# A change to a kernel

A Trainium2 kernel in raw Bass. Each change is traced through the code before it is run; then its result is given, and at the end why.

## The inputs

From the reference program:

~~~python
D_MODEL = 1024
BATCH = 1
SEQ = 256
DEPTH = 1
N_MEM = 256
ATTN_HEADS = 8
HEAD_DIM = 64
D_ATTN = ATTN_HEADS * HEAD_DIM
D_CONV = D_MODEL - D_ATTN
CONV_WIDTH = 31
Q_BLOCK = 128
MEM_HEADS = 4
MEM_HEAD_DIM = D_MODEL // MEM_HEADS
N_GROUPS = 4
EXPERTS_PER_GROUP = 8
N_EXPERTS = N_GROUPS * EXPERTS_PER_GROUP
TOP_K_IN_GROUP = 2
D_EXPERT = D_MODEL // 2
EPS = 1e-6
OFF_Q = 0
OFF_K = OFF_Q + D_ATTN
OFF_V = OFF_K + D_ATTN
OFF_F = OFF_V + D_ATTN
OFF_C = OFF_F + ATTN_HEADS
D_IN = OFF_C + 2 * D_CONV
HG_HEADS = 8
HG_DK = 128
HG_DV = 128
HG_WIDTH = HG_HEADS * HG_DK
HG_VWIDTH = HG_HEADS * HG_DV
HG_CHUNK = 64
NSA_HEADS = 16
NSA_KV = 4
NSA_GROUP = NSA_HEADS // NSA_KV
NSA_DH = 64
NSA_WIDTH = NSA_HEADS * NSA_DH
NSA_KVW = NSA_KV * NSA_DH
CMP_LEN = 32
CMP_STRIDE = 16
CMP_HIDDEN = 256
SEL_BLOCK = 64
SEL_TOPK = 16
WINDOW = 512
Q_BLOCK_2 = 64
ROPE_THETA = 500000.0
ROPE_DIM = NSA_DH // 4
D_FF = 4 * D_MODEL
PLE_DIM = 256
NEG = -1e30
N_IN = int(sum(IN_SIZES))
def setup_inputs(seed=0):
    out = dict(first_inputs(seed))
    for name, value in second_inputs(seed + 1).items():
        if name != "x":
            out[name + "_2"] = value
    return out
def setup_inputs(seed=0):
    import zlib
    import numpy as np
    out = dict(_drawn_inputs(seed))
    spreads = {}
    factors = {'b_dw': 2.804,
     'conv_ln_b': 3.82,
     'norm_mem_g': 4.055,
     'mem_norm_g': 4.771,
     'b_route_group': 21.56,
     'b_route_expert': 36.922,
     'cmp_pe_k_2': 8.0,
     'b_glu': 2.862,
     'norm_ffn_g': 8.0}
    for name, (base, spread) in spreads.items():
        noise = np.random.default_rng([zlib.crc32(name.encode()), seed]).standard_normal(out[name].shape)
        drawn = base * np.exp(spread * noise) if base else spread * noise
        out[name] = jnp.asarray(drawn.astype(out[name].dtype))
    for name, factor in factors.items():
        out[name] = (out[name] * factor).astype(out[name].dtype)
    return out
~~~

## The kernel

This version passes the check below. Parts that the changes do not touch are left out, as marked.

~~~python
from contextlib import ExitStack
import numpy as np
import concourse.bass as bass
from concourse import mybir
F32 = mybir.dt.float32
F32R = mybir.dt.float32r
I32 = mybir.dt.int32
U32 = mybir.dt.uint32
BF16 = mybir.dt.bfloat16
ALU = mybir.AluOpType
ACT = mybir.ActivationFunctionType
AX = mybir.AxisListType
P = 128
T, D = 256, 1024
TT, KT = T // P, D // P
EPS = 1e-6
BIG = 1e30
HEADS, HEAD_DIM = 8, 64
# ... lines 19 to 21 left out
MEM_HEADS, MEM_DIM = 4, 256
# ... lines 23 to 32 left out
HG_HEADS, CHUNK = 8, 64
NSA_HEADS, NSA_KV, NSA_DH = 16, 4, 64
# ... lines 35 to 37 left out
ROPE_DIM, ROPE_THETA = 16, 500000.0
D_FF = 4 * D
BANKS = 8
SLOT = 4096
PAGE = 2048
# ... lines 43 to 53 left out
    cols, parts = {}, []
# ... lines 55 to 65 left out
    half = ROPE_DIM // 2
    inv = (ROPE_THETA ** (-np.arange(half) * 2.0 / ROPE_DIM)).astype(np.float32)
# ... lines 68 to 85 left out
BY_COLUMNS = ("conv_g", "conv_a")
# ... lines 87 to 116 left out
    parts = [by_partition(by_name[w][r:r + k * P, c:c + n], k) for _, w, r, k, c, n in first + second]
    parts = [a.reshape(P, KT, 2, 256).transpose(0, 2, 1, 3) if unit[0] in BY_COLUMNS else a for a, unit in zip(parts, first + second)]
    parts = [a.reshape(P, KT, 2, 4, 64).transpose(0, 1, 3, 2, 4) if unit[0] in ("nq0", "nq1") else a for a, unit in zip(parts, first + second)]
    parts = [a.reshape(-1) for a in parts]
# ... lines 121 to 127 left out
    parts = [inputs["w_in"][0][:, f0:f0 + HEADS],
             np.concatenate([inputs["w_route_group"][0], experts], 1),
             inputs["w_in_2"][0][:, 6656:6656 + 3 * NSA_HEADS]]
    return np.ascontiguousarray(np.concatenate([by_partition(w, KT)[0] for w in parts], 1))
def two_blocks_kernel(nc, d, const_cols, out):
    ctx = ExitStack()
    with ctx:
# ... lines 135 to 138 left out
        ring = sb("ring", [P, 6 * SLOT])
# ... lines 140 to 153 left out
        def sem(name):
            if name not in sems:
                sems[name] = ctx.enter_context(nc.semaphore(name))
            return sems[name]
        for b in range(BANKS):
            sem(f"bank_filled{b}"), sem(f"bank_drained{b}")
        def page(i, start=0, size=PAGE):
            if i < 12:
                return arena[:, i * PAGE + start:i * PAGE + start + size]
            at = 3 * SLOT + (i - 12) * PAGE
            return ring[:, at + start:at + start + size]
        def parts(i):
            return parts_of_page[12 + i if i < 12 else i - 6][:, :]
        def grid(flat, a):
            return flat.rearrange("p (a b) -> p a b", a=a)
# ... lines 169 to 172 left out
        param_col, at = {}, 0
# ... lines 174 to 184 left out
        xT = grid(page(2), KT)
# ... lines 186 to 214 left out
        scores_diag, scores_cross = page(8), page(9, 0, 1024)
        scores_block = page(9, 512, HG_HEADS * TT * BLOCK).rearrange("p (h t q) -> p h t q", h=HG_HEADS, t=TT)
        factor_diag, factor_row = page(9, 0, 256), page(9, 1664, 256)
        hv, hg = grid(page(10), TT), grid(page(11), TT)
        gnorm = page(9, 1024, 128)
        w_gates = page(9, 1152, KT * 48).rearrange("p (k n) -> p k n", k=KT)
        sel_gates = grid(small[:, 352:352 + 96], TT)
        nq, nq_rot = grid(page(12), TT), grid(page(13), TT)
        nkv = ring[:, 3 * SLOT + 2 * PAGE:3 * SLOT + 2 * PAGE + TT * 1536].rearrange("p (t n) -> p t n", t=TT)
        mix_a, mix_b = grid(page(16), TT), grid(page(10), TT)
# ... lines 225 to 229 left out
        cmp_pT = page(13, 0, 1024).rearrange("p (t g q) -> p t g q", t=TT, g=NSA_KV)
# ... lines 231 to 250 left out
        proj_high, proj_rest = [grid(parts(n), KT) for n in (17, 1)]
# ... lines 252 to 264 left out
        for name, _, _, k, _, n in first_units + second_units:
# ... lines 266 to 294 left out
        pair_stages = {"out": ["out0", "out1"], "mem_o": ["mem_o0", "mem_o1"],
                       "branch_a": ["branch_a0", "branch_a1"], "branch_b": ["branch_b0", "branch_b1"],
                       "out2": ["out2_0", "out2_1"], "ple_gate": ["ple_gate0", "ple_gate1"]}
# ... lines 298 to 305 stand in the diff
        merged_high, merged_rest = [grid(parts(n), KT) for n in (14, 15)]
        last_high, last_rest = [grid(parts(n), KT) for n in (5, 16)]
# ... lines 308 to 313 left out
        for n, (name, _, slot, _, _) in enumerate(units):
# ... lines 315 to 358 left out
        def filled_by(eng, name):
            n = fills[name]
            eng.wait_ge(sem(f"bank_filled{n % BANKS}"), n // BANKS + 1)
            return ps[:, n % BANKS, :]
        def drained_by(eng, *names):
            for name in names:
                n = fills[name]
                eng.wait_ge(sem(f"bank_drained{n % BANKS}"), n // BANKS + 1)
        blocks1 = [dict(name=f"fa{t}", t=t, nk=P * (t + 1), n=t, scale=HEAD_DIM ** -0.5, heads=HEAD_OF,
                        p=page(9 + t, 0, HEADS * P * (t + 1)).rearrange("p (h k) -> p h k", h=HEADS),
                        pt=(page(9, 1024, 1024) if t == 0 else page(1)).rearrange("p (n q) -> p n q", q=P),
# ... lines 370 to 375 stand in the diff
                for branch, (kT, v0) in enumerate(((ksT, 768), (kwT, 1280))):
# ... lines 377 to 384 stand in the diff
                        out=f"y_bT{t}{half}", bias=False))
        def split_half(name, h):
            _, slot, k, n = unit_at[name]
# ... lines 388 to 394 left out
        half_of = lambda t: slice(t * P, t * P + P)
        pair_count = {stage: 4 * n for n, stage in enumerate(pair_stages)}
        turned_count = {"catT": 0, "crossO": 2, "mix2T": 6, "y_aT": 10, "y_bT": 14, "mergedT": 18, "pleT": 22}
# ... lines 398 to 408 left out
        def block_stats(blk):
            return [stat(64 + 24 * blk["n"] + 8 * j, 8) for j in range(3)]
        with nc.Block() as block:
            @block.tensor
            def _(pe):
# ... lines 414 to 433 left out
                def use(name):
                    _, slot, k, n = unit_at[name]
# ... lines 436 to 608 left out
                    tiles = HEADS * blk["nk"] // P
# ... lines 610 to 622 left out
                            mm = nc.tensor.matmul(bank[:, h * 64:h * 64 + 64], blk["pt"][:, n * nj + j, :], blk["v"](h, j),
                                                  start=j == 0, stop=j == nj - 1)
                    close_bank(mm, f"{blk['name']}O")
                def turn_scaled_probs(blk):
                    pe.wait_ge(sem("probs_scaled"), blk["n"] - 1)
                    nj = blk["nk"] // P
                    flat = blk["p"].rearrange("p h (j k) -> p (h j) k", k=P)
                    for f in range(HEADS * nj // 4):
                        name = f"{blk['name']}T{f}"
                        bank = open_bank(name)
                        for j in range(4):
                            mm = nc.tensor.transpose(bank[:, j * P:j * P + P], flat[:, 4 * f + j, :], ident)
                        close_bank(mm, name)
                def compressed_values(t, half):
                    o = by_out[t, half] = open_bank(f"y_bT{t}{half}", hold=True)
                    for i in range(4):
                        for u in range(2):
                            g = 2 * half + u
                            nc.tensor.matmul(o[64 * u:64 * u + 64, i * P:i * P + P], cmp_v[:, g, 64 * i:64 * i + 64], cmp_pT[:, t, g, :],
                                             start=i == 0, stop=False)
                def add_values(blk):
                    nj = blk["nk"] // P
                    o = by_out[blk["t"], blk["half"]]
                    drained_by(pe, *[f"{blk['name']}T{f}" for f in range(HEADS * nj // 4)])
                    probs = blk["pt"].rearrange("p (h j) q -> p h j q", j=nj)
                    for j in range(nj):
                        for u in range(2):
                            mm = nc.tensor.matmul(o[64 * u:64 * u + 64, :], blk["v"](u, j), probs[:, 4 * u:4 * u + 4, j, :],
                                                  start=False, stop=blk["branch"] == 1 and j == nj - 1)
                    if blk["branch"] == 1:
                        close_bank(mm, blk["out"])
# ... lines 654 to 918 left out
                        pe.wait_ge(sem("turned_high_ready"), turned_count["mix2T"] + 2 * h + 2)
# ... lines 920 to 924 left out
                        product(1, h, w_high["proj"][h], proj_rest).then_inc(sem("first_high_used" if h else "proj_half_used"), 1)
# ... lines 926 to 975 left out
                        pe.wait_ge(sem("xT_ready"), 1)
# ... lines 977 to 1019 left out
                drained_by(pe, *[f"{u}{t}" for u in ("nq0", "nq1", "kv0") for t in range(TT)])
# ... lines 1021 to 1027 left out
                drained_by(pe, "kcT0", "kcT1", "vcT0", "vcT1")
                w = [use("cmp_k"), use("cmp_v")]
                bank = open_bank("cmp_hid")
                for j in range(CMP_LEN // 2):
                    for kv in range(2):
                        mm = nc.tensor.matmul(bank[64 * kv:64 * kv + 4 * N_CMP, 0:CMP_HIDDEN], windows[:, kv, j // 8, :, j % 8], w[kv][:, j, :],
                                              start=j == 0, stop=j == CMP_LEN // 2 - 1)
# ... lines 1035 to 1042 stand in the diff
                    mm = nc.tensor.transpose(bank[:, c * P:c * P + P], cmp_hid[:, c * P:c * P + P], ident)
# ... lines 1044 to 1046 left out
                drained_by(pe, "cmp_hidT")
# ... lines 1048 to 1054 left out
                for g in range(NSA_KV):
                    for c in range(2):
# ... lines 1057 to 1062 stand in the diff
                    for i in range(NSA_HEADS // 2):
                        mm = nc.tensor.matmul(bank[:, 2 * i * N_CMP:2 * (i + 1) * N_CMP], nqT[:, i, t * P:t * P + P],
# ... lines 1065 to 1072 stand in the diff
                    for g in range(NSA_KV):
# ... lines 1074 to 1106 stand in the diff
                half_turned("mlpT", 0)
                feature_pair(["up0"], xT, lambda: normed_half("mlpT", 1, 6), lambda: half_turned("mlpT", 1))
# ... lines 1109 to 1164 left out
            def _(dve):
                V = nc.vector
                def step(ins, name="dve_step", wait=True):
                    counted(dve, ins, name, wait)
                def drain(ins, fill, wait=False):
                    drains(dve, ins, fill, wait)
                def wide(ap, shape):
                    return ap.to_broadcast(shape)
# ... lines 1173 to 1179 left out
                def normalize(src, dst, k, name):
                    sums, inv = stat(k, 2), stat(k + 2, 2)
# ... lines 1182 to 1224 left out
                    step(V.tensor_scalar(top, top, -blk["scale"], None, ALU.mult), "max_ready")
                def probs_turned(blk):
                    flat = blk["pt"]
                    for f in range(1, HEADS * blk["nk"] // P // 4, 2):
                        bank = filled_by(dve, f"{blk['name']}T{f}")
                        drain(V.tensor_copy(flat[:, 4 * f:4 * f + 4, :], grid(bank, 4)), f"{blk['name']}T{f}")
                def split_rest(stage, u, h):
                    if u < len(split_stages[stage]):
                        name = split_stages[stage][u]
                        dve.wait_ge(sem(f"{stage}_high_ready"), 2 * u + h + 1)
                        step(V.tensor_tensor(rest_half(name, h), split_half(name, h), w_high[stage][h].bitcast(F32), ALU.subtract),
                             f"{stage}_rest_ready", wait=False)
                def pair_rest(stage, c, h):
                    name = pair_stages[stage][c]
                    dve.wait_ge(sem("pair_high_ready"), pair_count[stage] + 2 * c + h + 1)
                    step(V.tensor_tensor(rest_half(name, h), split_half(name, h), pair_high[stage][2 * c + h].bitcast(F32), ALU.subtract),
                         "pair_rest_ready", wait=False)
# ... lines 1242 to 1245 left out
                        dve.wait_ge(sem("turned_high_ready"), turned_count[tag] + 2 * t + f + 1)
# ... lines 1247 to 1252 left out
                def inverse_sums(blk):
                    dve.wait_ge(sem("probs_ready"), blk["n"] + 1)
                    _, sums, inv = block_stats(blk)
                    step(V.reciprocal(inv, sums))
# ... lines 1257 to 1283 left out
                            dve.wait_ge(sem("dve_step"), counts["dve_step"] - len(blocks) + 1)
# ... lines 1285 to 1380 left out
                    dve.wait_ge(sem("turned_high_ready"), turned_count["catT"] + h + 1)
# ... lines 1382 to 1417 left out
                    dve.wait_ge(sem("turned_high_ready"), turned_count["crossO"] + f + 1)
# ... lines 1419 to 1557 left out
                        dve.wait_ge(sem("turned_high_ready"), turned_count["mix2T"] + 2 * f + t + 1)
# ... lines 1559 to 1620 left out
                for h in range(HG_HEADS):
                    step(V.tensor_scalar(hb[:, h * T:h * T + T], hb[:, h * T:h * T + T], rest[:, h:h + 1], lb[:, h:h + 1], ALU.mult, ALU.add),
# ... lines 1623 to 1637 stand in the diff
                            bank = filled_by(dve, f"level{n}_{f}")
                            drain(V.tensor_copy(scores_cross[:, f * 512:f * 512 + 512], bank), f"level{n}_{f}")
                        return
                    if n <= len(IN_BLOCK):
# ... lines 1642 to 1644 left out
                        if n == 0:
                            drain(V.tensor_tensor(dst, bank, wide(mask, [P, HG_HEADS * TT, BLOCK]), ALU.mult), "level0", wait=True)
                        else:
                            drain(V.copy_predicated(dst, wide(mask.bitcast(U32), [P, HG_HEADS * TT, BLOCK]), bank), f"level{n}", wait=True)
                        return
                    for f in range(4):
# ... lines 1651 to 1656 left out
                        drain(ins, f"level{n}_{f}", wait=True)
# ... lines 1658 to 1664 left out
                def rotate(src, dst, n):
                    for t in range(TT):
# ... lines 1667 to 1674 left out
                        step(V.tensor_tensor(a[2], x2, cos, ALU.mult), wait=False)
# ... lines 1676 to 1681 stand in the diff
                    b, e = halves(hb), halves(hx[n % 2])
                    mid = wide(b[:, :, 0, L - 1:L], [P, n_blocks, L])
                    if L >= CHUNK:
                        step(V.tensor_tensor(b[:, :, 1, :], b[:, :, 1, :], mid, ALU.add))
                    step(V.tensor_tensor(e[:, :, 0, :], mid, b[:, :, 0, :], ALU.subtract), wait=False)
# ... lines 1687 to 1689 left out
                        place_blocks()
# ... lines 1691 to 1705 stand in the diff
                rotate(nq, nq_rot, NSA_HEADS)
# ... lines 1707 to 1709 left out
                drained_by(dve, *[f"kv{c}{t}" for c in range(3) for t in range(TT)])
# ... lines 1711 to 1745 left out
                step(V.memset(page(9, 0, 1024), 0.0), wait=False)
# ... lines 1747 to 1753 stand in the diff
                for u in range(2):
# ... lines 1755 to 1757 left out
                for j in range(4):
                    bank = filled_by(dve, f"y_aT{j}")
# ... lines 1760 to 1771 stand in the diff
                    live = cmp_p[:, t, :, 0:N_CMP]
                    bank = filled_by(dve, f"cmpS{t}")
                    scored = bank[:, 0:NSA_HEADS * N_CMP].rearrange("p (c j u n) -> p c j u n", c=2, j=4, u=2)
                    for odd in range(2):
                        own = live.rearrange("p (c u j) n -> p c u j n", c=2, u=2)[:, :, odd]
                        ins = V.tensor_tensor(own, scored[:, :, :, odd], wide(bias[:, t, :].unsqueeze(1).unsqueeze(1), [P, 2, 4, N_CMP]), ALU.add)
# ... lines 1778 to 1783 stand in the diff
                    if h < 3:
# ... lines 1785 to 1838 stand in the diff
                                                stat(k + 2 * t + c, 1)))
                    if c == 0:
                        step(V.tensor_tensor(src[:, t, cut], src[:, t, cut], gain[:, cut], ALU.mult), wait=False)
                def add_normed(src, k, t, gain, done="dve_step", cuts=1):
# ... lines 1843 to 1846 left out
                    for c in range(cuts):
# ... lines 1848 to 1862 stand in the diff
                    for c in range(2):
                        drained_by(dve, f"out2_{c}{t}")
# ... lines 1865 to 1872 left out
                for c in range(8):
# ... lines 1874 to 1876 left out
                    for f in range(2):
                        if c:
                            split_rest("mlp", c, f)
                        drained_by(dve, f"up{c}{f}")
# ... lines 1881 to 1910 left out
            def _(act):
                S = nc.scalar
                def step(ins, name="act_step", wait=True):
                    counted(act, ins, name, wait)
                def drain(ins, fill, wait=False):
                    drains(act, ins, fill, wait)
# ... lines 1917 to 1937 left out
                def exponentials(blk):
                    act.wait_ge(sem("max_ready"), blk["n"] + 1)
                    top, sums, _ = block_stats(blk)
                    for h in range(HEADS):
                        ins = S.activation(blk["p"][:, h, :], blk["p"][:, h, :], ACT.Exp, bias=top[:, h:h + 1], scale=blk["scale"],
                                           accum_out=sums[:, h:h + 1])
                    step(ins, "probs_ready")
                def probs_turned(blk):
                    for f in range(0, HEADS * blk["nk"] // P // 4, 2):
                        bank = filled_by(act, f"{blk['name']}T{f}")
                        drain(S.copy(blk["pt"][:, 4 * f:4 * f + 4, :], grid(bank, 4)), f"{blk['name']}T{f}")
# ... lines 1949 to 1972 left out
                def pair_split(stage, c, h):
                    name = pair_stages[stage][c]
                    act.wait_ge(sem(f"weights_landed{unit_at[name][1]}"), landed_value[name])
                    step(S.copy(pair_high[stage][2 * c + h], split_half(name, h)), "pair_high_ready", wait=False)
                def half_high(tag, high, t):
                    for f in range(2):
                        bank = filled_by(act, f"{tag}{t}{f}")
                        step(S.copy(high[:, 4 * f:4 * f + 4, half_of(t)], grid(bank, 4)), "turned_high_ready", wait=False)
                def copy_out(fill, dst, func=ACT.Copy, scale=1.0):
                    bank = filled_by(act, fill)
                    drain(S.activation(dst, bank, func, scale=scale), fill)
# ... lines 1984 to 2142 left out
                drain(S.copy(factor_row, bank[:, 0:T]), "factor")
                for c in range(2):
                    split_high("proj", 3, c)
                    for f in range(2):
                        at = (4 * c + 2 * f) * T
                        drained_by(act, f"hq{c}{f}")
                        step(S.activation(hx[0][:, at:at + 512], hq[:, at:at + 512], ACT.Sigmoid), "hq_sigmoid", wait=False)
                for c in range(2):
                    split_high("proj", 4, c)
                    for f in range(2):
                        at = (4 * c + 2 * f) * T
                        drained_by(act, f"hf{c}{f}")
                        step(S.activation(hb[:, at:at + 512], hb[:, at:at + 512], ACT.Sigmoid), "hf_sigmoid", wait=False)
                def projection(u):
# ... lines 2157 to 2163 stand in the diff
                            copy_out(f"{name}{i}", hg[:, i, cut], ACT.Silu, row)
                        elif name[:2] == "nq":
# ... lines 2166 to 2174 stand in the diff
                for n in range(1, len(LEVELS) + 1):
# ... lines 2176 to 2181 left out
                    if n == 1:
                        bank = filled_by(act, "sel_gates")
# ... lines 2184 to 2189 stand in the diff
                projection(16)
                for key, dst, n in (("nqT", nqT, 4), ("nq_rotT", nq_rotT, 4), ("ksT", ksT, 1), ("kwT", kwT, 1)):
                    if key == "ksT":
                        root()
                    for f in range(n):
                        bank = filled_by(act, f"{key}{f}")
                        drain(S.copy(dst[:, 2 * f:2 * f + 2, :], grid(bank, 2)), f"{key}{f}")
# ... lines 2197 to 2203 left out
                drain(S.copy(cmp_hidT, grid(bank[:, 0:2 * P], 2)), "cmp_hidT")
                pair_split("branch_a", 0, 1)
# ... lines 2206 to 2248 stand in the diff
                    for c in range(2):
# ... lines 2250 to 2256 left out
                drained_by(act, "mlpT00", "mlpT01", "mlpT10", "mlpT11")
                step(S.copy(x_high, xT), "x_high_ready", wait=False)
# ... lines 2259 to 2296 left out
            def _(pool):
# ... lines 2298 to 2307 left out
                pool.dma_start(gnorm, d["hg_gnorm_2"][0].partition_broadcast(P)).then_inc(sem("gnorm_landed"), 16)
                pool.dma_start(w_gates, narrow("gates")).then_inc(sem("gates_landed"), 16)
                with nc.allow_non_contiguous_dma("small weights, read once"):
# ... lines 2311 to 2316 stand in the diff
                pool.dma_start(p_tok, d["p_2"][0, 0].rearrange("(t p) n -> p t n", p=P)).then_inc(sem("p_landed"), 16)
# ... lines 2318 to 2320 left out
            def _(sp):
# ... lines 2322 to 2450 left out
~~~

## The check

Each version is built for the chip and then run in the instruction-level simulator with its race detector on. The run must end, and the outputs must be finite and agree with the reference within bounds. A version can fail by a data race, a semaphore race, a deadlock, NaN or inf, wrong values, a read of memory that it has not written, or a refusal by the build. The simulator fills memory that was never written with NaN and refuses most reads of bytes that still belong to an earlier tile.

## Change 1, to the kernel above

~~~diff
--- before.py
+++ after.py
@@ -298,8 +298,8 @@
         pair_high = {"out": [grid(parts_of_page[n][:, :], KT // 2) for n in (24, 25, 10, 11)],
                      "mem_o": [grid(parts(n), KT // 2) for n in (2, 4, 3, 7)],
                      "branch_a": [grid(parts(n), KT // 2) for n in (17, 1, 3, 12)],
-                     "branch_b": [grid(parts(n), KT // 2) for n in (9, 3, 4, 5)],
-                     "out2": [grid(parts(n), KT // 2) for n in (6, 17, 13, 3)],
+                     "branch_b": [grid(parts(n), KT // 2) for n in (9, 3, 1, 17)],
+                     "out2": [grid(parts(n), KT // 2) for n in (6, 4, 13, 5)],
                      "ple_gate": [grid(parts(n), KT // 2) for n in (3, 14, 4, 15)]}
         y_a_high, y_a_rest = [grid(parts(n), KT) for n in (11, 2)]
         y_b_high, y_b_rest = [grid(parts(n), KT) for n in (2, 11)]
@@ -370,6 +370,8 @@
                         q=lambda h, t=t: qT1[64 * (h % 2):64 * (h % 2) + 64, h // 2, t * P:t * P + P],
                         k=lambda h, nk: kT1[64 * (h % 2):64 * (h % 2) + 64, h // 2, 0:nk],
                         v=lambda h, j: v1[:, j, h * 64:h * 64 + 64], bias=True) for t in range(TT)]
+        PROBS = [(6, 0), (6, 1024), (7, 0), (7, 1024), (17, 0), (6, 0), (7, 0), (6, 0)]
+        PROBS_T = [(8, 0), (8, 1024), (1, 0), (1, 1024), (8, 0), (12, 0), (8, 0), (12, 0)]
         blocks2 = []
         for t in range(TT):
             for half in range(2):
@@ -377,8 +379,8 @@
                     n = len(blocks2)
                     blocks2.append(dict(
                         name=f"nsa{branch}{t}{half}", t=t, nk=P * (t + 1), n=2 + n, scale=1.0, branch=branch, half=half, heads=range(HEADS),
-                        p=page((6, 7, 17)[n % 3], 0, HEADS * P * (t + 1)).rearrange("p (h k) -> p h k", h=HEADS),
-                        pt=page((8, 12)[n % 2], 0, HEADS * P * (t + 1)).rearrange("p (n q) -> p n q", q=P),
+                        p=page(*PROBS[n], HEADS * P * (t + 1)).rearrange("p (h k) -> p h k", h=HEADS),
+                        pt=page(*PROBS_T[n], HEADS * P * (t + 1)).rearrange("p (n q) -> p n q", q=P),
                         q=lambda h, t=t, half=half: nq_rotT[64 * (h // 4):64 * (h // 4) + 64, 4 * half + h % 4, t * P:t * P + P],
                         k=lambda h, nk, kT=kT, half=half: kT[64 * (h // 4):64 * (h // 4) + 64, half, 0:nk],
                         v=lambda u, j, v0=v0, half=half: nkv[:, j, v0 + (2 * half + u) * 64:v0 + (2 * half + u) * 64 + 64],
@@ -1035,8 +1037,8 @@
                 close_bank(mm, "cmp_hid")
                 unit_last_fill["cmp_k"] = unit_last_fill["cmp_v"] = "cmp_hid"
                 drained_by(pe, *[f"nq_rotT{j}" for j in range(4)], "ksT0", "kwT0")
-                scores(blocks2[0])
-                scores(blocks2[1])
+                for n in range(2):
+                    scores(blocks2[n])
                 drained_by(pe, "cmp_hid")
                 bank = open_bank("cmp_hidT")
                 for c in range(2):
@@ -1057,6 +1059,7 @@
                         mm = nc.tensor.matmul(bank[0:N_CMP, g * 64:g * 64 + 64], cmp_hidT[:, c, 64 + g * N_CMP:64 + g * N_CMP + N_CMP],
                                               cmp_wv2[:, c, :], start=c == 0, stop=c == 1)
                 close_bank(mm, "cmp_v")
+                scores(blocks2[2])
                 drained_by(pe, "cmp_kT", *[f"nqT{j}" for j in range(4)])
                 for t in range(TT):
                     bank = open_bank(f"cmpS{t}")
@@ -1065,8 +1068,12 @@
                                               cmp_kT[:, i // 4, :, :], start=True, stop=True)
                     close_bank(mm, f"cmpS{t}")
                 drained_by(pe, *[f"y_aT{j}" for j in range(4)])
-                for t in range(TT):
-                    split_tokens("branch_a", 0, t, {})
+                split_tokens("branch_a", 0, 0, {})
+                turn_scaled_probs(blocks2[0])
+                scores(blocks2[3])
+                split_tokens("branch_a", 0, 1, {})
+                turn_scaled_probs(blocks2[1])
+                scores(blocks2[4])
                 for t in range(TT):
                     pe.wait_ge(sem("cmp_probs_ready"), t + 1)
                     bank = open_bank(f"cmpT{t}")
@@ -1074,33 +1081,40 @@
                         mm = nc.tensor.transpose(bank[:, g * P:g * P + P],
                                                  cmp_p[:, t, 4 * g:4 * g + 4, :].rearrange("p h n -> p (h n)"), ident)
                     close_bank(mm, f"cmpT{t}")
-                scores(blocks2[2])
-                turn_scaled_probs(blocks2[0])
-                for t in range(TT):
-                    split_tokens("branch_a", 1, t, {})
+                split_tokens("branch_a", 1, 0, {})
                 drained_by(pe, "cmpT0", "cmpT1", "cmp_v")
-                for i in range(3, len(blocks2) + 2):
-                    if i < len(blocks2):
-                        scores(blocks2[i])
-                    if i - 2 < len(blocks2):
-                        turn_scaled_probs(blocks2[i - 2])
-                    blk = blocks2[i - 3]
-                    if blk["branch"] == 0:
-                        compressed_values(blk["t"], blk["half"])
-                    add_values(blk)
+                compressed_values(0, 0)
+                add_values(blocks2[0])
+                add_values(blocks2[1])
+                turn_scaled_probs(blocks2[2])
+                scores(blocks2[5])
+                split_tokens("branch_a", 1, 1, {})
+                turn_scaled_probs(blocks2[3])
+                compressed_values(0, 1)
+                add_values(blocks2[2])
+                add_values(blocks2[3])
+                scores(blocks2[6])
+                turn_scaled_probs(blocks2[4])
                 def merged(t):
                     pe.wait_ge(sem("merged_ready"), t + 1)
                     turn_half("mergedT", mix_a, t)
-                def merged_first():
-                    merged(0)
                 half_turned("y_bT", 0)
                 split_tokens("branch_b", 0, 0, {})
-                add_values(blocks2[-1])
+                compressed_values(1, 0)
+                add_values(blocks2[4])
+                turn_scaled_probs(blocks2[5])
+                scores(blocks2[7])
+                add_values(blocks2[5])
                 split_tokens("branch_b", 1, 0, {})
+                turn_scaled_probs(blocks2[6])
+                compressed_values(1, 1)
+                add_values(blocks2[6])
+                turn_scaled_probs(blocks2[7])
+                merged(0)
+                add_values(blocks2[7])
                 half_turned("y_bT", 1)
-                split_tokens("branch_b", 0, 1, {})
-                merged_first()
-                split_tokens("branch_b", 1, 1, {})
+                for c in range(2):
+                    split_tokens("branch_b", c, 1, {})
                 half_turned("mergedT", 0)
                 split_token_pair("out2", {(0, 1): lambda: merged(1), (1, 0): lambda: half_turned("mergedT", 1),
                                           (1, 1, 4): lambda: normed_half("mlpT", 0, 5)})
@@ -1623,15 +1637,13 @@
                          "forget2_ready", wait=False)
                 dve.wait_ge(sem("forget2_ready"), HG_HEADS)
                 step(V.tensor_scalar(hk, hb, -1.0, 1.0, ALU.mult, ALU.add), "level_ready")
-                step(V.tensor_tensor(xT, proj_high.bitcast(F32), proj_rest.bitcast(F32), ALU.add), "xT_ready", wait=False)
-                for h in range(2):
-                    split_rest("proj", 5, h)
-                step(V.memset(scores_diag, 0.0), wait=False)
+                split_rest("proj", 5, 0)
                 dve.wait_ge(sem("log_forget"), 1)
                 dve.wait_ge(sem("consts_landed"), 16 * 2)
                 for h in range(HG_HEADS):
                     step(V.tensor_tensor_scan(hb[:, h * T:h * T + T], const("chunk_reset"), hx[0][:, h * T:h * T + T], 0.0, ALU.mult, ALU.add),
                          wait=h == HG_HEADS - 1)
+                split_rest("proj", 5, 1)
                 def level_drains(n):
                     if n and LEVELS[n - 1] == P:
                         for f in range(2):
@@ -1676,6 +1688,16 @@
                         step(V.tensor_tensor(a[3], x1, sin, ALU.mult))
                         step(V.tensor_tensor(dv[:, :, 0:half], a[0], a[1], ALU.subtract), wait=False)
                         step(V.tensor_tensor(dv[:, :, half:ROPE_DIM], a[2], a[3], ALU.add), "rotated")
+                def beside_exponentials(n):
+                    if n == 1:
+                        step(V.tensor_tensor(xT, proj_high.bitcast(F32), proj_rest.bitcast(F32), ALU.add), "xT_ready", wait=False)
+                    if n in (2, 3):
+                        step(V.memset(scores_diag[:, 1024 * (n - 2):1024 * (n - 1)], 0.0), wait=False)
+                    if n in (4, 5):
+                        dve.wait_ge(sem("gnorm_landed"), 16)
+                        drained_by(dve, *[f"hg{c}{t}" for c in range(2) for t in range(TT)])
+                        g = grid(hg[:, n - 4, :], HG_HEADS)
+                        step(V.tensor_tensor(g, g, wide(gnorm.unsqueeze(1), [P, HG_HEADS, P]), ALU.mult), wait=False)
                 for n, L in enumerate(LEVELS, 1):
                     halves = lambda flat: flat.rearrange("p (n r l) -> p n r l", r=2, l=L)
                     n_blocks = HG_HEADS * T // (2 * L)
@@ -1691,15 +1713,10 @@
                     if n == len(LEVELS):
                         for h in range(2):
                             split_rest("proj", 5 + n, h)
+                    beside_exponentials(n)
                     dve.wait_ge(sem("decay_ready"), n)
                     step(V.tensor_tensor(e[:, :, 0, :], e[:, :, 0, :], halves(hk)[:, :, 0, :], ALU.mult), wait=False)
                     step(V.tensor_tensor(e[:, :, 1, :], e[:, :, 1, :], halves(hq)[:, :, 1, :], ALU.mult), "level_ready")
-                    if n == 4:
-                        dve.wait_ge(sem("gnorm_landed"), 16)
-                        drained_by(dve, *[f"hg{c}{t}" for c in range(2) for t in range(TT)])
-                        for t in range(TT):
-                            g = grid(hg[:, t, :], HG_HEADS)
-                            step(V.tensor_tensor(g, g, wide(gnorm.unsqueeze(1), [P, HG_HEADS, P]), ALU.mult), wait=False)
                     for h in range(2 if n < len(LEVELS) else 0):
                         split_rest("proj", 5 + n, h)
                 drained_by(dve, *[f"nq{c}{t}" for c in range(2) for t in range(TT)])
@@ -1747,7 +1764,6 @@
                 step(V.memset(cmp_kT, 0.0), wait=False)
                 pair_rest("branch_a", 0, 0)
                 softmax(blocks2[0])
-                pair_rest("branch_a", 0, 1)
                 softmax(blocks2[1])
                 bank = filled_by(dve, "cmp_kT")
                 by_pair = bank[:, 0:NSA_KV * N_CMP].rearrange("p (c u n) -> p c u n", c=2, u=2)
@@ -1760,12 +1776,25 @@
                     two = slice(2 * j, 2 * j + 2)
                     dve.wait_ge(sem("turned_high_ready"), turned_count["y_aT"] + j + 1)
                     drain(V.tensor_tensor(y_a_rest[:, two, :], grid(bank, 2), y_a_high[:, two, :].bitcast(F32), ALU.subtract), f"y_aT{j}")
-                def gate_branch_a(c):
-                    dve.wait_ge(sem("mix_gates_ready"), 2)
-                    for t in range(TT):
-                        bank = filled_by(dve, f"branch_a{c}{t}")
-                        m = mix_a[:, t, c * 512:c * 512 + 512]
-                        drain(V.tensor_tensor(m, m, bank, ALU.mult), f"branch_a{c}{t}")
+                pair_rest("branch_a", 0, 1)
+                softmax(blocks2[2])
+                def gated_inverse(blk):
+                    at = 16 * (blk["branch"] + 1) + 8 * blk["half"]
+                    _, _, inv = block_stats(blk)
+                    inverse_sums(blk)
+                    step(V.tensor_tensor(inv, inv, sel_gates[:, blk["t"], at:at + 8], ALU.mult), "gated_inverse_ready", wait=False)
+                def gate_branch_a(c, t):
+                    bank = filled_by(dve, f"branch_a{c}{t}")
+                    m = mix_a[:, t, c * 512:c * 512 + 512]
+                    drain(V.tensor_tensor(m, m, bank, ALU.mult), f"branch_a{c}{t}")
+                def output_rest_b(t, half_):
+                    four = slice(4 * half_, 4 * half_ + 4)
+                    bank = filled_by(dve, f"y_bT{t}{half_}")
+                    dve.wait_ge(sem("turned_high_ready"), turned_count["y_bT"] + 2 * t + half_ + 1)
+                    drain(V.tensor_tensor(y_b_rest[:, four, half_of(t)], grid(bank, 4), y_b_high[:, four, half_of(t)].bitcast(F32), ALU.subtract),
+                          f"y_bT{t}{half_}")
+                dve.wait_ge(sem("sel_gates_ready"), 1)
+                gated_inverse(blocks2[0])
                 seen, bias = grid(const("cmp_seen"), TT), grid(const("cmp_bias"), TT)
                 tops = [stat(0, 16), stat(16, 16)]
                 for t in range(TT):
@@ -1778,6 +1807,7 @@
                     drain(ins, f"cmpS{t}", wait=True)
                     step(V.tensor_reduce(tops[t], live, AX.X, ALU.max))
                     step(V.tensor_tensor(live, live, wide(tops[t].unsqueeze(2), [P, NSA_HEADS, N_CMP]), ALU.subtract), "cmp_shifted")
+                gated_inverse(blocks2[1])
                 bank = filled_by(dve, "cmp_v")
                 for h in range(4):
                     ins = V.tensor_copy(cmp_v[32 * h:32 * h + N_CMP, :, h * 64:h * 64 + 64], grid(bank[0:N_CMP, 0:256], 4))
@@ -1785,54 +1815,50 @@
                         step(ins)
                     else:
                         drain(ins, "cmp_v", wait=True)
+                probs_turned(blocks2[0])
+                drained_by(dve, *[f"g{b}{c}{t}" for b in "ab" for c in range(2) for t in range(TT)])
+                gate_branch_a(0, 0)
+                softmax(blocks2[3])
+                pair_rest("branch_a", 1, 0)
+                gated_inverse(blocks2[2])
                 for t in range(TT):
                     live = cmp_p[:, t, :, 0:N_CMP]
                     dve.wait_ge(sem("cmp_exp_ready"), t + 1)
                     step(V.tensor_reduce(tops[t], live, AX.X, ALU.add))
                     step(V.reciprocal(tops[t], tops[t]))
-                    dve.wait_ge(sem("sel_gates_ready"), 1)
                     step(V.tensor_tensor(tops[t], tops[t], sel_gates[:, t, 0:NSA_HEADS], ALU.mult))
                     step(V.tensor_tensor(live, live, wide(tops[t].unsqueeze(2), [P, NSA_HEADS, N_CMP]), ALU.mult))
                     step(V.tensor_tensor(live, live, wide(seen[:, t, :].unsqueeze(1), [P, NSA_HEADS, N_CMP]), ALU.mult), "cmp_probs_ready")
-                gate_branch_a(0)
+                probs_turned(blocks2[1])
+                gate_branch_a(0, 1)
+                pair_rest("branch_a", 1, 1)
+                softmax(blocks2[4])
+                gated_inverse(blocks2[3])
+                output_rest_b(0, 0)
+                probs_turned(blocks2[2])
+                gate_branch_a(1, 0)
+                softmax(blocks2[5])
+                gated_inverse(blocks2[4])
+                pair_rest("branch_b", 0, 0)
+                probs_turned(blocks2[3])
+                output_rest_b(0, 1)
+                gate_branch_a(1, 1)
+                pair_rest("branch_b", 0, 1)
+                softmax(blocks2[6])
+                probs_turned(blocks2[4])
+                gated_inverse(blocks2[5])
                 for h in range(2):
-                    pair_rest("branch_a", 1, h)
-                def scale_probs(blk):
-                    at = 16 * (blk["branch"] + 1) + 8 * blk["half"]
-                    _, _, inv = block_stats(blk)
-                    inverse_sums(blk)
-                    step(V.tensor_tensor(inv, inv, sel_gates[:, blk["t"], at:at + 8], ALU.mult))
-                    step(V.tensor_tensor(blk["p"], blk["p"], wide(inv.unsqueeze(2), [P, HEADS, blk["nk"]]), ALU.mult), "probs_scaled")
-                def output_rest_b(t, half_):
-                    four = slice(4 * half_, 4 * half_ + 4)
-                    bank = filled_by(dve, f"y_bT{t}{half_}")
-                    dve.wait_ge(sem("turned_high_ready"), turned_count["y_bT"] + 2 * t + half_ + 1)
-                    drain(V.tensor_tensor(y_b_rest[:, four, half_of(t)], grid(bank, 4), y_b_high[:, four, half_of(t)].bitcast(F32), ALU.subtract),
-                          f"y_bT{t}{half_}")
-                scale_probs(blocks2[0])
-                softmax(blocks2[2])
-                probs_turned(blocks2[0])
-                pair_rest("branch_b", 0, 0)
-                gate_branch_a(1)
-                for i in range(3, len(blocks2) + 2):
-                    if i - 2 < len(blocks2):
-                        scale_probs(blocks2[i - 2])
-                    if i < len(blocks2):
-                        softmax(blocks2[i])
-                    if i - 2 < len(blocks2):
-                        probs_turned(blocks2[i - 2])
-                    blk = blocks2[i - 3]
-                    if blk["branch"] == 1:
-                        output_rest_b(blk["t"], blk["half"])
-                    if i >= len(blocks2):
-                        pair_rest("branch_b", (i - len(blocks2) + 1) // 2, (i - len(blocks2) + 1) % 2)
-                def merge(t):
-                    for c in range(2):
-                        bank = filled_by(dve, f"branch_b{c}{t}")
-                        cut = slice(c * 512, c * 512 + 512)
-                        drain(V.tensor_tensor(mix_b[:, t, cut], mix_b[:, t, cut], bank, ALU.mult), f"branch_b{c}{t}", wait=True)
-                        step(V.tensor_tensor(mix_a[:, t, cut], mix_a[:, t, cut], mix_b[:, t, cut], ALU.add),
-                             "merged_ready" if c else "dve_step")
+                    pair_rest("branch_b", 1, h)
+                probs_turned(blocks2[5])
+                softmax(blocks2[7])
+                gated_inverse(blocks2[6])
+                output_rest_b(1, 0)
+                def merge_half(t, c):
+                    bank = filled_by(dve, f"branch_b{c}{t}")
+                    cut = slice(c * 512, c * 512 + 512)
+                    drain(V.tensor_tensor(mix_b[:, t, cut], mix_b[:, t, cut], bank, ALU.mult), f"branch_b{c}{t}", wait=True)
+                    step(V.tensor_tensor(mix_a[:, t, cut], mix_a[:, t, cut], mix_b[:, t, cut], ALU.add),
+                         "merged_ready" if c else "dve_step")
                 def half_sums(src, k, t, c, gain):
                     cut = slice(c * 512, c * 512 + 512)
                     step(V.tensor_tensor_reduce(normed[:, t, cut], src[:, t, cut], src[:, t, cut], 1.0 / D, 0.0, ALU.mult, ALU.add,
@@ -1848,15 +1874,19 @@
                         cut = slice(c * D // cuts, (c + 1) * D // cuts)
                         step(V.scalar_tensor_tensor(out=x[:, t, cut], in0=src[:, t, cut], scalar=v, in1=x[:, t, cut], op0=ALU.mult, op1=ALU.add),
                              done, wait=cuts == 1)
-                pair_rest("branch_b", 1, 1)
+                merge_half(0, 0)
+                probs_turned(blocks2[6])
+                gated_inverse(blocks2[7])
+                merge_half(0, 1)
+                probs_turned(blocks2[7])
                 output_rest_b(1, 1)
                 for h in range(2):
                     pair_rest("out2", 0, h)
-                merge(0)
                 half_rest("mergedT", merged_high, merged_rest, 0)
                 for h in range(2):
                     pair_rest("out2", 1, h)
-                merge(1)
+                for c in range(2):
+                    merge_half(1, c)
                 half_rest("mergedT", merged_high, merged_rest, 1)
                 dve.wait_ge(sem("gains_landed"), 48)
                 for t in range(TT):
@@ -2157,7 +2187,8 @@
                     name = split_stages["proj"][u]
                     c = int(name[2])
                     for i in range(2):
-                        split_high("proj", u + 1, i)
+                        if (u, i) != (4, 0):
+                            split_high("proj", u + 1, i)
                         cut = slice(c * 512, c * 512 + 512)
                         row = factor[:, i:i + 1]
                         if name[:2] == "hg":
@@ -2166,9 +2197,12 @@
                             bank = filled_by(act, f"{name}{i}")
                             S.activation(nq[:, i, cut], bank, ACT.Copy, scale=factor_nq[:, i:i + 1])
                             drain(S.activation(nq_rot[:, i, cut], bank, ACT.Copy, scale=factor_nq[:, i:i + 1]), f"{name}{i}")
+                        elif name[:2] in ("ga", "gb"):
+                            copy_out(f"{name}{i}", {"ga": mix_a, "gb": mix_b}[name[:2]][:, i, cut], ACT.Sigmoid, row)
                         else:
-                            copy_out(f"{name}{i}", {"hi": hv, "kv": nkv, "ga": mix_a, "gb": mix_b}[name[:2]][:, i, cut], scale=row)
+                            copy_out(f"{name}{i}", {"hi": hv, "kv": nkv}[name[:2]][:, i, cut], scale=row)
                 act.wait_ge(sem("factor_ready"), 1)
+                split_high("proj", 5, 0)
                 act.wait_ge(sem("forget2_ready"), HG_HEADS)
                 step(S.activation(hx[0], hb, ACT.Ln), "log_forget")
                 projection(4)
@@ -2184,6 +2218,7 @@
                         for t in range(TT):
                             ins = S.activation(sel_gates[:, t, :], bank[:, 48 * t:48 * t + 48], ACT.Copy, scale=factor[:, t:t + 1])
                         drain(ins, "sel_gates", wait=True)
+                step(S.activation(sel_gates, sel_gates, ACT.Sigmoid), "sel_gates_ready", wait=False)
                 for u in (13, 14, 15):
                     projection(u)
                 root()
@@ -2206,43 +2241,46 @@
                 for j in range(4):
                     bank = filled_by(act, f"y_aT{j}")
                     step(S.copy(y_a_high[:, 2 * j:2 * j + 2, :], grid(bank, 2)), "turned_high_ready", wait=False)
-                exponentials(blocks2[0])
-                exponentials(blocks2[1])
+                for n in range(3):
+                    exponentials(blocks2[n])
                 for t in range(TT):
                     act.wait_ge(sem("cmp_shifted"), t + 1)
                     live = cmp_p[:, t, :, 0:N_CMP]
                     step(S.activation(live, live, ACT.Exp), "cmp_exp_ready", wait=False)
-                drained_by(act, *[f"g{b}{c}{t}" for b in "ab" for c in range(2) for t in range(TT)])
-                step(S.activation(sel_gates, sel_gates, ACT.Sigmoid), "sel_gates_ready", wait=False)
-                step(S.activation(page(16), page(16), ACT.Sigmoid), "mix_gates_ready", wait=False)
-                step(S.activation(page(10), page(10), ACT.Sigmoid), "mix_gates_ready", wait=False)
                 filled_by(act, "cmpS1")
-                for h in range(2):
-                    pair_split("branch_a", 1, h)
-                for t in range(TT):
-                    bank = filled_by(act, f"cmpT{t}")
-                    drain(S.copy(cmp_pT[:, t, :, :], grid(bank, NSA_KV)), f"cmpT{t}")
+                pair_split("branch_a", 1, 0)
                 def output_high_b(t, half):
                     bank = filled_by(act, f"y_bT{t}{half}")
                     step(S.copy(y_b_high[:, 4 * half:4 * half + 4, half_of(t)], grid(bank, 4)), "turned_high_ready", wait=False)
-                for i in range(2, len(blocks2) + 2):
-                    probs_turned(blocks2[i - 2])
-                    if i > 2 and blocks2[i - 3]["branch"] == 1:
-                        output_high_b(blocks2[i - 3]["t"], blocks2[i - 3]["half"])
-                    if i < len(blocks2):
-                        exponentials(blocks2[i])
-                    if i == 2:
-                        pair_split("branch_b", 0, 0)
-                        filled_by(act, "branch_a11")
-                        pair_split("branch_b", 0, 1)
-                    if i == len(blocks2) - 1:
-                        pair_split("branch_b", 1, 0)
+                probs_turned(blocks2[0])
+                exponentials(blocks2[3])
+                pair_split("branch_a", 1, 1)
+                probs_turned(blocks2[1])
+                for t in range(TT):
+                    bank = filled_by(act, f"cmpT{t}")
+                    drain(S.copy(cmp_pT[:, t, :, :], grid(bank, NSA_KV)), f"cmpT{t}")
+                exponentials(blocks2[4])
+                output_high_b(0, 0)
+                probs_turned(blocks2[2])
+                pair_split("branch_b", 0, 0)
+                exponentials(blocks2[5])
+                probs_turned(blocks2[3])
+                output_high_b(0, 1)
+                pair_split("branch_b", 0, 1)
+                pair_split("branch_b", 1, 0)
+                exponentials(blocks2[6])
+                probs_turned(blocks2[4])
                 pair_split("branch_b", 1, 1)
-                for h in range(2):
-                    pair_split("out2", 0, h)
+                probs_turned(blocks2[5])
+                output_high_b(1, 0)
+                exponentials(blocks2[7])
+                probs_turned(blocks2[6])
+                probs_turned(blocks2[7])
+                pair_split("out2", 0, 0)
                 output_high_b(1, 1)
+                pair_split("out2", 0, 1)
+                half_high("mergedT", merged_high, 0)
                 pair_split("out2", 1, 0)
-                half_high("mergedT", merged_high, 0)
                 filled_by(act, "branch_b01")
                 pair_split("out2", 1, 1)
                 def residual(t):
@@ -2311,6 +2349,10 @@
                     for u in range(2):
                         pool.dma_start(cmp_wk2[:, :, u, :], rows(d["cmp_wk2_2"][0], 2)).then_inc(sem("cmp_w2_landed"), 16)
                     pool.dma_start(cmp_wv2, rows(d["cmp_wv2_2"][0], 2)).then_inc(sem("cmp_w2_landed"), 16)
+                for n, blk in enumerate(blocks2):
+                    _, _, inv = block_stats(blk)
+                    pool.wait_ge(sem("gated_inverse_ready"), n + 1)
+                    nc.gpsimd.tensor_tensor(blk["p"], blk["p"], inv.unsqueeze(2).to_broadcast([P, HEADS, blk["nk"]]), ALU.mult).then_inc(sem("probs_scaled"), 1)
                 filled_by(pool, "y_bT11")
                 for dst, name in ((gain_mix, "norm_post_mix_2"), (gain_mlp, "norm_post_mlp_2")):
                     pool.dma_start(dst, d[name][0].partition_broadcast(P)).then_inc(sem("gains_landed"), 16)
~~~

### Trace

Step 1, the hunks in order.
- `pair_high`: branch_b moves from pages 9,3,4,5 to 9,3,1,17; out2 from 6,17,13,3 to 6,4,13,5.
- `PROBS`/`PROBS_T`: new places for `p` and `pt` of the eight blocks (pages 6, 7, 17 and 8, 1, 12).
- PE: scores, turns, value products and branch products are reordered, so fill numbers change.
- DVE: xT add, score memset and gnorm product move into `beside_exponentials`; `scale_probs` becomes `gated_inverse` on `gated_inverse_ready`; gating, softmax and rests are reordered.
- ACT: gates take Sigmoid at copy-out; `sel_gates_ready` moves earlier; splits and turned copies are reordered.
- Pool: eight multiplies of `blk["p"]` by `inv`, incrementing `probs_scaled`.

Step 2, the Pool multiply. Is it legal and ordered? Both inputs and the output are in SBUF: `p` on pages 6, 7, 17, `inv` from `stat`. Of the on-chip memories, the Trainium skill bars GpSimd only from PSUM. `inverse_sums` waits `probs_ready` at n+1, so the exponentials have completed; then `gated_inverse_ready` reaches idx+1 and Pool waits `n + 1`. PE waits `blk["n"] - 1`, which is idx+1 since `n=2+n`: 1 for block 0, 5 for block 4, 8 for block 7. Each core serves its own partitions, and no partition is crossed. DVE calls `gated_inverse` in the order 0,1,2,3,4,5,6,7, so the counts match.

Step 3, `sel_gates_ready`. One Sigmoid now runs in place after the `sel_gates` drain with `wait=True`; DVE waits for 1 before `gated_inverse(blocks2[0])`, and all later users follow on DVE. `mix_gates_ready` loses both its wait and its increments. The gates arrive through `copy_out`, and DVE now does `drained_by(dve, *[f"g{b}{c}{t}" ...])` before `gate_branch_a(0, 0)`. `mix_b` is covered by the same wait. Closed.

Step 4, `p` pages against earlier `p`. Block 5 has `(6, 0)` over blocks 0 and 1. `softmax(blocks2[5])` needs the fills of `scores(blocks2[5])`, which PE issues after `turn_scaled_probs` of 0 and 1; matmuls complete in program order by the Trainium skill's TensorE page. Block 6 on page 7 over 2 and 3: `scores(blocks2[6])` follows both turns. Block 7 on page 6 over 5: `scores(blocks2[7])` follows the turn of 5. Block 4 on page 17 over the branch_a half (0,0): `scores(blocks2[4])` follows `split_tokens("branch_a", 0, 1, {})`. All ordered.

Step 5, `pt` pages. Blocks 2 and 3 lie on page 1, over branch_a (0,1); their turns come after both branch_a c=0 products. Block 4 on page 8 over blocks 0 and 1: turned after `add_values(blocks2[1])`. Block 6 on page 8: turned after `add_values(blocks2[4])`. Block 7 on page 12: turned after `add_values(blocks2[5])`. Block 5 on page 12 over branch_a (1,1): turned after branch_a (1,1) products. Closed.

Step 6, deadlock over banks around the middle. PE fills run S3 (2), branch_a01, T1 (2), S4 (4), cmpT0, cmpT1. With eight banks cmpT0 needs the second S3 bank drained, and `softmax(blocks2[3])` stands on DVE before the cmp_probs loop. cmpT1 needs branch_a01 drained by `gate_branch_a(0, 1)`, which follows `probs_turned(blocks2[1])`; that needs only T1, already turned once `probs_scaled` is 2. No cycle there.

Step 7, branch_b halves on ACT. Half (0,1), page 3: written after `output_high_b(0, 1)`, whose fill y_bT01 is closed by `add_values(blocks2[3])`, after the branch_a (1,1) products that read page 3. Half (1,0), page 1: read last by `add_values(blocks2[2])` and `[3]` as `pt`; the same y_bT01 fill covers both. Ordered.

Step 8, half (1,1), page 17. ACT runs:
`probs_turned(blocks2[4])`
`pair_split("branch_b", 1, 1)`.
Block 4 keeps `p` at `(17, 0)` with 8·256 = 2048 columns. The destination is `pair_high["branch_b"][3]`, `grid(parts(17), 4)`, all 2048 columns. `parts(17)` is `parts_of_page[11]`, ring column 11·2048 = 22528; `page(17)` starts at 12288 + 5·2048 = 22528. The names and the earlier use point to the same bytes. Who reads them last? `turn_scaled_probs(blocks2[4])`: nj = 2, four banks f = 0..3, and f = 3 reads `flat[:, 12..15]`, columns 1536 to 2047.
What does ACT wait for? `for f in range(0, HEADS * blk["nk"] // P // 4, 2)` gives `range(0, 4, 2)`: f = 0 and 2. T1 and T3 belong to DVE's `range(1, ..., 2)`. ACT therefore knows that T2 has completed, but not T3.

Step 9, can another wait supply T3? `pair_split` waits only on `weights_landed` for branch_b1, and `pair_split("branch_b", 1, 0)` already met the same `landed_value` before `exponentials(blocks2[6])`. That exponential's `max_ready` comes from DVE's `softmax(blocks2[6])`, which needs `scores(blocks2[6])`, issued on PE before the turn of block 4, and DVE runs `probs_turned(blocks2[4])` only afterwards. The slot loads on SP are left out, but a load behind a fill later than T3 would have to wait on branch_b0's products, which need y_bT work further on. ACT drains of T0 and T2 say nothing of T3. So the T3 transposes read columns 1536..2047 of page 17 while the ACT copy may write them; nothing orders the pair.

Step 10, same pattern at the end. `probs_turned(blocks2[7])` then `pair_split("out2", 0, 0)` writes page 6, where block 7 has `(6, 0)`, 2048 columns. Again ACT has seen T0 and T2 of block 7 only, and T3 reads columns 1536..2047. `output_high_b(1, 1)`, whose fill comes after T3, stands after the split. In the version before, block 7 was on page 7 and page 6 held block 6, whose T3 precedes block 7's T0 on PE, so ACT was covered. The printed lines add no new wait; out2_0's landing wait is in left-out lines.

Step 11, the rest. out2 (0,1) on page 4 and (1,1) on page 5 no longer meet branch_b; (1,0) on page 13 follows `output_high_b(1, 1)`, after `compressed_values(1, 1)`. `pair_count` keeps its stage numbering, and ACT's order of splits stays a0, a1, b0, b1, out2, matching DVE's order. The `split_high("proj", 5, 0)` move is matched by skipping `(4, 0)`, so its count is kept.

Step 12, weighing. Counts, legality and the traced bank chain hold. Two writes by ACT are unordered with PE's last transposes: page 17 first, page 6 later. In the usual timing the transposes finish during ACT's copy of T2, so values could come out right, but the detector judges by ordering. The forecast is a data race, first between `pair_split("branch_b", 1, 1)` and the T3 transposes of block 4.

Verdict before the run: it fails with a data race (chance of passing: 9 in 100).

### Result

The version failed with a data race.

~~~text
RaceCondition: Single-core race (core 0)
WRITE(parts11) without proper synchronization with prior op READ(ring) which is PE instruction #4019, but this WRITE is only synchronized with PE instructions through #4018.
Prior Instruction I-4854 :  PE Matmult wait:S[bank_drained6]>=25 out=[dt.float32@ps_set+3072:[[4096, 128], [1, 128]]] in=[dt.float32@consts_set:[[1916, 128], [1, 128]], dt.float32@ring_set+24064:[[24576, 128], [1, 128]]] start_tensor_calc=True stop_tensor_calc=True is_transpose=True tile_size=(128, 128) tile_position=(0, 0) 
Current Instruction I-9208 : ACT TensorCopy wait:S[weights_landed0]>=208 out=[dt.float32r@parts11_set:[[2048, 128], [1, 2048]]] in=[dt.float32@ring_set+2048:[[24576, 128], [1, 2048]]]  update:S[pair_high_ready]++1
~~~

## Trying a fix

Step 8 found this race, and step 10 its twin on page 6. `parts11` is `page(17)`; the PE read at ring column 24064 = 22528 + 1536 opens block 4's T3 (#4019), while I-9208 covers only T2 (#4018). ACT needs each block's T3 fill before its split.

~~~diff
--- before.py
+++ after.py
@@ -2271,4 +2271,5 @@
                 exponentials(blocks2[6])
                 probs_turned(blocks2[4])
+                filled_by(act, f"{blocks2[4]['name']}T3")
                 pair_split("branch_b", 1, 1)
                 probs_turned(blocks2[5])
@@ -2277,4 +2278,5 @@
                 probs_turned(blocks2[6])
                 probs_turned(blocks2[7])
+                filled_by(act, f"{blocks2[7]['name']}T3")
                 pair_split("out2", 0, 0)
                 output_high_b(1, 1)
~~~

The T3 bank closes after the last read of `p`, so both writes to pages 17 and 6 become ordered. The waits add no increments. T3 of block 4 needs y_bT01 drained and T3 of block 7 needs T0 of block 6 drained; ACT's and DVE's shares of those come earlier, so no cycle is seen. The remaining risk is another race among the many moved lines that the first stop hid. Chance of passing: 80 in 100.

The patched version deadlocked.

~~~text
DeadlockException: Deadlock detected!
simulate(): machine quiescent with 28 timeline(s) still parked — deadlock:
  core 0 I-10020: parked on SemWait { wait: SyncWait { sync_type: semaphore, id: 112, ant_name: Some("bank_filled6"), wait_mode: sem_ge_imm, wait_value: Some(29), wait_reg: None }, receive_overhead_ns: 0 }
  core 0 I-10236: parked on DeviceAcquire { device: Engine { engine: DVE, component: WAIT_STAGE }, role: OTHER, parts: DeviceParts { mask: 65535, mode: 0 } }
  core 0 I-10237: parked on DeviceAcquire { device: Engine { engine: DVE, component: WAIT_STAGE }, role: OTHER, parts: DeviceParts { mask: 65535, mode: 0 } }
  core 0 I-10238: parked on DeviceAcquire { device: Engine { engine: DVE, component: WAIT_STAGE }, role: OTHER, parts: DeviceParts { mask: 65535, mode: 0 } }
[cut]
~~~

### A second try, on top of the first

The race is gone; a bank deadlock that it hid now shows. The race message puts block 4's T3 in bank 6 behind `bank_drained6` 25, so fill 206. Then come `branch_b00` (207, bank 7), `y_bT10`, T5's four banks and block 7's scores; the third of these is fill 215, again bank 7. It needs `branch_b00` drained, but the change puts `merge_half(0, 0)` behind `softmax(blocks2[7])`, which waits for all four score fills. PE and DVE wait for each other. The value 29 on bank 6 is fill 230, a second-token branch_b product that PE never reaches; its waiter is likely a weight load. The other parked DVE entries name no semaphore, and the list is cut. `merge_half(0, 0)` must precede that softmax; moving only it keeps PE's order.

~~~diff
--- before.py
+++ after.py
@@ -1851,7 +1851,4 @@
                     pair_rest("branch_b", 1, h)
                 probs_turned(blocks2[5])
-                softmax(blocks2[7])
-                gated_inverse(blocks2[6])
-                output_rest_b(1, 0)
                 def merge_half(t, c):
                     bank = filled_by(dve, f"branch_b{c}{t}")
@@ -1860,4 +1857,8 @@
                     step(V.tensor_tensor(mix_a[:, t, cut], mix_a[:, t, cut], mix_b[:, t, cut], ALU.add),
                          "merged_ready" if c else "dve_step")
+                merge_half(0, 0)
+                softmax(blocks2[7])
+                gated_inverse(blocks2[6])
+                output_rest_b(1, 0)
                 def half_sums(src, k, t, c, gain):
                     cut = slice(c * 512, c * 512 + 512)
@@ -1875,5 +1876,4 @@
                         step(V.scalar_tensor_tensor(out=x[:, t, cut], in0=src[:, t, cut], scalar=v, in1=x[:, t, cut], op0=ALU.mult, op1=ALU.add),
                              done, wait=cuts == 1)
-                merge_half(0, 0)
                 probs_turned(blocks2[6])
                 gated_inverse(blocks2[7])
~~~

`branch_b00` needs only halves and rests that DVE and ACT supply earlier, so its drain frees bank 7 for block 7's scores. `branch_b10` is drained before DVE needs T7's later banks. Semaphore totals stay the same, and both mix pages are complete by then. The fourth score fill meets the bank held for `y_bT10`; the passing version held a bank over eight fills, so a skip likely exists. Later moved lines remain the risk. Chance of passing: 77 in 100.

The patched version passed the check.

The run confirms that the two T3 waits and the earlier `merge_half(0, 0)` together end in a pass; the patched version was not run on a chip. It cures both faults. Block 7's softmax and the two splits give up their earlier places; PE's new order stays. The page 6 wait was not tested alone. Fill 215 and the skip of a held bank rest on the left-out `scores` and `open_bank`. The printed part of the deadlock message names neither PE's wait nor the one in DVE's softmax; that pair is inferred from the fill count and from the pass.

## Why change 1 failed

The rule comes from the code and the message: of PE's own work, a fill wait proves only what comes up to that fill, and T1 and T3 are in DVE's share of the turns. Before the change, branch_b (1,1) lay on page 5, and no block's `p` was there.

A chip is exposed as well: the Trainium skill's architecture page has engines synchronised only through semaphores and calls unsynchronised access to one memory a real hazard. Whether the values would come out wrong is not run.

The second fault has its own rule, from `bank_drained` and eight banks: no engine may wait for a fill while the drain which that fill's bank needs stands later in its own program. Before the change, PE issued the branch_b products after all of the blocks' scores, so no softmax stood before a drain that its scores needed.

The trace in hindsight. The forecast was right about the first failure. Step 8 decided it: page 17 shared, ACT covering f = 0 and 2, T3 uncovered.

Step 9 left slot loads on SP open, and step 8 took `parts(17)` and `page(17)` as one from names; the message settles both. Step 10's fault, block 7's T3 against `pair_split("out2", 0, 0)` on page 6, follows from the printed waits unless the landing wait of out2_0, which rests on left-out lines, already covers T3; it is in no message, and its wait was not run alone.

Step 6 followed the banks only around the middle, up to cmpT1, and step 12 counted that chain as sound. The deadlock lay further on, at block 7's scores behind `branch_b00`, and showed only once the race was mended. The same count of eight fills, carried to the last product, would have found it. The patched version passed, which bears out the split counts of step 11.

To carry over. When a buffer is moved onto another's bytes and two engines share the drains of its last reader's fills, check that the write is ordered after the last fill, by a wait for it or for later work or through another engine's wait; the writing engine's waits for its own alternate fills may stop short of it. When fills are reordered, count the banks through to the last fill, and check that each drain a fill needs comes before any wait for that fill on the draining engine.
